# A change to a kernel

A Trainium2 kernel in Tile. Each change is traced through the code before it is run; then its result is given, and at the end why.

## The inputs

From the reference program:

~~~python
D_MODEL = 2048
BATCH = 1
SEQ = 256
DEPTH = 1
ATT_HEADS = 16
ATT_KV_HEADS = 2
HEAD_DIM = 64
ATT_WIDTH = ATT_HEADS * HEAD_DIM
KV_WIDTH = ATT_KV_HEADS * HEAD_DIM
GROUP = ATT_HEADS // ATT_KV_HEADS
WINDOW = 128
BLOCK = 128
ROT_DIM = HEAD_DIM // 4
ROPE_THETA = 500000.0
HG_HEADS = 8
HG_EXPAND = 128
HG_HEAD_V = 128
HG_F_WIDTH = HG_HEADS * HG_EXPAND
HG_V_WIDTH = HG_HEADS * HG_HEAD_V
CHUNK = 64
N_LB = DEPTH + 1
FFN_HIDDEN = ((8 * D_MODEL // 3 + 255) // 256) * 256
N_MOD = 6
IN_COLS = ATT_WIDTH + 2 * KV_WIDTH + 2 * HG_F_WIDTH + 2 * HG_V_WIDTH + 2 * D_MODEL
EPS = 1e-6
DEPTH_2 = 2
N_MIXERS = 2
GRID_W = 64
N_META = 16
NORM_EPS = 1e-6
ATTN_HEADS = 16
ATTN_KV_HEADS = 8
ATTN_GROUP = ATTN_HEADS // ATTN_KV_HEADS
ATTN_HEAD_DIM = 128
ATTN_WIDTH = ATTN_HEADS * ATTN_HEAD_DIM
ATTN_KV_WIDTH = ATTN_KV_HEADS * ATTN_HEAD_DIM
ATTN_IN = 2 * ATTN_WIDTH + 2 * ATTN_KV_WIDTH
Q_BLOCK = 128
ROPE_THETA_2 = 10000.0
ROPE_AXIS_DIM = ATTN_HEAD_DIM // 2
GLA_HEADS = 4
def setup_inputs(seed=0):
    out = dict(first_inputs(seed))
    for name, value in second_inputs(seed + 1).items():
        if name != "x":
            out[name + "_2"] = value
    return out
def setup_inputs(seed=0):
    import zlib
    import numpy as np
    out = dict(_drawn_inputs(seed))
    spreads = {}
    factors = {'hg_lower_bounds': 2.785,
     'attn_q_norm_2': 8.0,
     'attn_k_norm_2': 8.0,
     'gla_o_norm_2': 26.086,
     'post_norm_2': 2.746}
    for name, (base, spread) in spreads.items():
        noise = np.random.default_rng([zlib.crc32(name.encode()), seed]).standard_normal(out[name].shape)
        drawn = base * np.exp(spread * noise) if base else spread * noise
        out[name] = __import__('jax').numpy.asarray(drawn.astype(out[name].dtype))
    for name, factor in factors.items():
        out[name] = (out[name] * factor).astype(out[name].dtype)
    return out
~~~

## The kernel

This version passes the check below. Parts that the changes do not touch are left out, as marked.

~~~python
from contextlib import ExitStack
import concourse.bass as bass
import concourse.tile as tile
from concourse import mybir
from concourse._compat import with_exitstack
F32 = mybir.dt.float32
F32R = mybir.dt.float32r
I32 = mybir.dt.int32
U8 = mybir.dt.uint8
AF = mybir.ActivationFunctionType
ALU = mybir.AluOpType
AX = mybir.AxisListType
PSUM = bass.MemoryType.PSUM
D = 2048
S = 256
META = 16
T2 = S + META
KT = D // 128
HID = 5632
FGROUPS = [16, 16, 12]
CW = 1024
KG = [2, 2, 2, 2, 2, 2, 4]
KP = [2, 2, 2, 2, 2, 2, 2]
G1 = 28
GF = 6
G2 = 6
TF = S + 2
QSTEP = 2.0
KEYS2 = "k0 v0 k1 k2 v1 k3 k4 v2 k5 k6 v3 k7"
ORDER2 = [(t[0], int(t[1])) for t in KEYS2.split()]
_q, _r = 0, [("v", n) for n in range(8) if ("v", n) not in ORDER2] + [
    ("g", n) for n in range(16)]
for _i in range(48 - len(ORDER2)):
    if _q < 16 and _i >= _q * QSTEP:
        ORDER2.append(("q", _q))
        _q += 1
    else:
        ORDER2.append(_r.pop(0))
SEQ3 = "w0 v0 w1 v1 w2 g0 v2 w3 g1 v3 g2 g3"
ORDER3 = [("l", 0, 0)]
for _t in SEQ3.split():
    for _w, _n in dict(w=(("q", 2), ("k", 2)), v=(("v", 4),), g=(("g", 4),))[_t[0]]:
        ORDER3 += [(_w, int(_t[1]), _i) for _i in range(_n)]
NSLOT = 22
NT1 = 12
NT2 = 5
NRAW = 5
NADA = 5
C1 = 21
HG0 = 5
RATE0 = 0.01
LAG = 2
MID = ()
NHOLD = 5
NSPLIT = 3
AHEAD = 4.0
AHEADA = 3.0
SLACK = 1.0
HOP = dict(pe=0.2, dve=0.1, act=0.3)
RATES = (0.7, 0.55, 0.85, 0.2)
FORCE = 2.0
_VCOLS = {}
_n = 0
for _name, _w in [("c", 16), ("bada", 96), ("gpm", 16), ("gqm", 16), ("gpf", 16), ("gqf", 16),
                  ("hglb", 16), ("hgn", 1), ("pre", 32), ("post", 32), ("qn", 1), ("kn", 1),
                  ("gkb", 16), ("gon", 4), ("sink", 16)]:
    _VCOLS[_name] = (_n, _w)
    _n += _w
NVEC = _n
_FCOLS = {}
_n = 0
for _name, _w in [("ident", 128), ("ones", 128), ("perm1", 128), ("cos2", T2),
# ... lines 73 to 75 left out
NFC = _n
NUC = 7 * 64 + 128 + 64
def _tile_chunks(ap, nk):
    kc = nk if nk <= 8 else nk // 2
    return [ap[:, k0 * 128:(k0 + kc) * 128] for k0 in range(0, nk, kc)]
def _mod_flow():
    flow, j0 = [], 0
    for g, p in zip(KG, KP):
        pe = [("pe", j0, p, i) for i in range(4 * p)]
        dve = [("dve", s, j, half) for j in range(j0 + p, j0 + g) for s in range(2)
               for half in range(2)]
        at = [((i + 1.0) / len(l), n, x) for n, l in enumerate((dve, pe))
              for i, x in enumerate(l)]
        flow.append([x for _, _, x in sorted(at)])
        j0 += g
    return flow
# ... lines 92 to 114 left out
class Clock:
    def __init__(self):
        self.t = dict(pe=0.0, dve=0.0, act=0.0, dma=0.0)
        self.uses = {}
        self.end = 0.0
        self.table = None
    @staticmethod
    def span(ap):
        dims = list(ap.ap)
        p, lo = divmod(ap.offset, dims[0][0] or 1 << 30)
        return (ap.tensor.name, lo, lo + sum((n - 1) * s for s, n in dims[1:]) + 1, p,
                p + dims[0][1])
    def issue(self, key, cost, outs, ins):
        t = self.t[key]
        spans = [(self.span(o), True) for o in outs] + [(self.span(i), False) for i in ins]
        for (name, lo, hi, p, q), write in spans:
            for l, h, w, k, end, a, b in self.uses.get(name, ()):
                if l < hi and lo < h and a < q and p < b and (w or write):
                    t = max(t, end + (HOP.get(k, 0.0) if k != key else 0.0))
        end = t + cost
# ... lines 135 to 138 left out
        for (name, lo, hi, p, q), write in spans:
            u = [e for e in self.uses.get(name, ())
                 if e[4] > old and not (e[2] == write and e[3] == key and lo <= e[0]
                                        and e[1] <= hi and p <= e[5] and e[6] <= q)]
            u.append((lo, hi, write, key, end, p, q))
            self.uses[name] = u
        self.end = max(self.end, end)
    def follow(self, tile, before):
        ends = [e[4] for e in self.uses.pop(before, ())]
        if ends:
            self.uses[tile] = [(0, 1 << 30, True, None, max(ends), 0, 128)]
TABLES = {AF.Sigmoid: ("sig",), AF.Tanh: ("sig", "exp"), AF.Exp: ("exp",), AF.Ln: ("ln",),
          AF.Sin: ("sin",), AF.Sqrt: ("sqrt",)}
class Timed:
    def __init__(self, engine, clock, key, cost):
        self.engine, self.clock, self.key, self.cost = engine, clock, key, cost
    def __getattr__(self, name):
        f = getattr(self.engine, name)
        def issue(*args, **kw):
# ... lines 158 to 166 left out
            if self.key == "act":
                sets = TABLES.get(kw.get("func"))
                if sets and self.clock.table not in sets:
                    self.clock.table = sets[0]
                    cost += 1.28
# ... lines 172 to 176 left out
def body(ctx, tc, a, out, dbg=None):
    nc = tc.nc
    ctx.enter_context(tc.manual_schedule())
    cst = ctx.enter_context(tc.tile_pool(name="cst", bufs=1))
    wraw = ctx.enter_context(tc.tile_pool(name="wraw", bufs=NRAW))
    whp = ctx.enter_context(tc.tile_pool(name="whp", bufs=NSPLIT))
    wlp = ctx.enter_context(tc.tile_pool(name="wlp", bufs=NSPLIT))
    sm = ctx.enter_context(tc.tile_pool(name="sm", bufs=4))
    slp = ctx.enter_context(tc.tile_pool(name="slp", bufs=NSLOT))
    t1p = ctx.enter_context(tc.tile_pool(name="t1p", bufs=NT1))
    t2p = ctx.enter_context(tc.tile_pool(name="t2p", bufs=NT2))
    ps = ctx.enter_context(tc.tile_pool(name="ps", bufs=8, space=PSUM))
    rings = {}
    def taken(pool, n, tile):
        r = rings.setdefault(pool, [])
        r.append(tile.tensor.name)
        if len(r) > n:
            clock.follow(r[-1], r[-1 - n])
        return tile
    def bank(name):
        return ps.tile([128, 512], F32, tag="b", name=name)
    def slot(name, dt=F32):
        return slp.tile([128, 4 * T2], dt, tag="s", name=name)
    def slot4(name, dt=F32):
        return slot(name, dt)[:, :4 * S].rearrange("p (a t) -> p a t", a=4)
    def tiles(name, n, T, dt=F32):
        sl = {}
        class Lazy:
            def __getitem__(self, i):
                if i // 4 not in sl:
                    sl[i // 4] = slot(f"{name}{i // 4}", dt)
                return sl[i // 4][:, (i % 4) * T:(i % 4 + 1) * T]
            def two(self, i):
                return sl[i // 4][:, (i % 4) * T:(i % 4 + 2) * T].rearrange(
                    "p (a t) -> p a t", a=2)
        return Lazy()
    def t1(name="t1", T=S):
        return t1p.tile([128, T2], F32, tag="t", name=name)[:, :T]
    def t2(name="t2", n=2, T=S):
        return t2p.tile([128, 2 * T2], F32, tag="t", name=name)[:, :n * T].rearrange(
            "p (a t) -> p a t", a=n)
    def small(name, n):
        return sm.tile([128, n], F32, tag=name, name=name)
    clock = Clock()
    TE = Timed(nc.tensor, clock, "pe", lambda n, kw: n / 2400.0 * (
        4.0 if "lhsT" in kw and kw["lhsT"].dtype == F32 else 1.0) + 0.0025 if n > 16 else 0.11)
    VE = Timed(nc.vector, clock, "dve", lambda n, kw: max(0.07 + n / 960.0, 0.13))
    SE = Timed(nc.scalar, clock, "act", lambda n, kw: 0.1 + n / 1200.0)
    SY = Timed(nc.sync, clock, "dma", lambda n, kw: n * 512 / 390e3)
# ... lines 226 to 229 left out
    def dump(name, ap):
        if dbg and name in dbg:
            SY.dma_start(out=dbg[name], in_=ap)
    vec = cst.tile([128, NVEC], F32, name="vec")
    fc = cst.tile([128, NFC], F32, name="fc")
    uc = cst.tile([128, NUC], U8, name="uc")
# ... lines 236 to 238 left out
    def load_x():
        t = slot("x")
        SY.dma_start(out=t, in_=a["xt"][len(x) // 4])
        xs.append(t)
        x.extend(t[:, i * T2:(i + 1) * T2] for i in range(4))
    for _ in range(4):
        load_x()
    def V(name, i=0, n=1):
        o, w = _VCOLS[name]
        return vec[:, o + i:o + i + n]
    def C(name, i=0, n=None):
        o, w = _FCOLS[name]
        n = w - i if n is None else n
        return fc[:, o + i:o + i + n]
    ident = C("ident")
    ones = C("ones")
    identr = cst.tile([128, 128], F32R, name="identr")
    maskr = cst.tile([128, 2 * 128], F32R, name="maskr")
    hh = [cst.tile([128, T2], F32R, name=f"hh{k}") for k in range(KT)]
    hl = [cst.tile([128, T2], F32R, name=f"hl{k}") for k in range(KT)]
    mod = cst.tile([128, 6 * KT], F32, name="mod")
    ada2 = cst.tile([128, 1], F32, name="ada2")
    gcol = cst.tile([128, 4, KT], F32, name="gcol")
    r2 = cst.tile([128, T2], F32, name="r2")
    eps1 = cst.tile([128, 1], F32, name="eps1")
    spare1 = cst.tile([128, 1], F32, name="spare1")
# ... lines 265 to 268 left out
    def raw_tile(name):
        return taken("raw", NRAW, wraw.tile([128, CW], F32, tag="raw", name=name))
    def dma_chunks(upto):
        while ptr["dma"] < min(upto, len(plan)):
            i = ptr["dma"]
            n = plan[i].shape[1]
            raws[i] = raw_tile("raw")
            SY.dma_start(out=raws[i][:, :n], in_=plan[i])
            ptr["dma"] += 1
    def split_hi(upto):
        while ptr["hi"] < min(upto, len(plan)):
            i = ptr["hi"]
            n = plan[i].shape[1]
            dma_chunks(i + 1)
            wh = taken("wh", NSPLIT, whp.tile([128, CW], F32R, tag="wh", name="wh"))
            SE.copy(wh[:, :n], raws[i][:, :n])
            splits[i] = [wh, None]
            ptr["hi"] += 1
    def split_lo(upto):
        while ptr["lo"] < min(upto, len(plan)):
            i = ptr["lo"]
            n = plan[i].shape[1]
            split_hi(i + 1)
            wl = taken("wl", NSPLIT, wlp.tile([128, CW], F32R, tag="wl", name="wl"))
            tt(out=wl[:, :n], in0=raws.pop(i)[:, :n], in1=splits[i][0][:, :n].bitcast(F32),
               op=ALU.subtract)
            splits[i][1] = wl
            ptr["lo"] += 1
    def next_chunk():
        i = ptr["use"]
        ptr["use"] += 1
        split_lo(i + 1)
        split_hi(i + NSPLIT)
        return splits.pop(i)
    def later_chunks():
        i = ptr["use"]
        split_lo(i + NSPLIT - 1)
        split_hi(i + NSPLIT)
        dma_chunks(i + NSPLIT + 1)
    def mm3(o, wh, wl, xh, xl, first, last, skip=False):
        kw = dict(skip_group_check=True) if skip else {}
        TE.matmul(o, lhsT=wh, rhs=xh, start=first, stop=False, **kw)
        TE.matmul(o, lhsT=wh, rhs=xl, start=False, stop=False, **kw)
        TE.matmul(o, lhsT=wl, rhs=xh, start=False, stop=last, **kw)
    bg = []
    st_ = dict(quota=0.0, rate=0.0)
    def spawn(gen, name=None):
        bg.append([name, gen, clock.end])
    def advance(item):
        clock.end = 0.0
        try:
            next(item[1])
        except StopIteration:
            bg.remove(item)
            return True
        item[2] = clock.end
        return clock.end > 0.0
    def bg_step(count=True):
        t = clock.t
        end = t["pe"]
        ready = lambda: t["dve"] < end + AHEAD and t["act"] < end + AHEADA
        for item in list(bg):
            if not ready():
# ... lines 332 to 336 left out
        st_["quota"] = min(st_["quota"] + st_["rate"], 4.0)
        if st_["quota"] >= 1.0 and (ready() or st_["quota"] >= FORCE):
            st_["quota"] -= 1.0
            later_step()
    done = set()
    def until(*keys):
        while any(k not in done for k in keys):
            yield 0.0
    held = dict(n=0, most=NHOLD)
    def acquire(n):
        while held["n"] + n > held["most"]:
            yield 0.0
        held["n"] += n
    def release(n):
        held["n"] -= n
    def settle(cond):
        slack = SLACK
        while not cond():
            moved = False
            for item in list(bg):
                if item[2] <= clock.t["pe"] + slack:
                    moved = advance(item) or moved
                    if cond():
                        return
            if not moved:
                slack += 1.0
                assert slack < 99.0, "work that waits for itself"
    def finish(*names):
        settle(lambda: not any(b[0] in names for b in bg))
    kept = [0, 0]
    needs = {}
    def keep(n, m=0):
        kept[0] += n
        kept[1] += m
    def fits(n, m=0):
        return kept[0] + n <= NT1 - 1 and kept[1] + m <= NT2
    def space(n):
        while not fits(n):
            yield 0.0
        keep(n)
    def room(evac, n):
        return evac not in needs or fits(*needs[evac](n))
    wave = dict(left=0, most=0)
    done.add("r2")
    def last_tiles(one):
        for n in range(KT - 1):
            one(n, False)
        ready_sqrt()
        finish("y")
        one(KT - 1, True)
    def run(nk, hi, lo, T, evac, n, last=False):
        wave["most"] -= 1
        settle(lambda: wave["left"] <= max(wave["most"], 0))
        acc = bank("acc")
        kc = nk if nk <= 8 else nk // 2
        for k0 in range(0, nk, kc):
            wh, wl = next_chunk()
            for kk in range(kc):
# ... lines 395 to 397 left out
                if kk in MID:
                    bg_step(False)
            if last and k0 + kc == nk:
                return evac(n, acc[:, :T])
            later_chunks()
            if k0 + kc == nk:
                settle(lambda: "r2" in done and room(evac, n))
                clock.end = 0.0
                evac(n, acc[:, :T])
            bg_step()
    def newton(v, r, t):
        stt(out=t, in0=r, scalar=-0.5, in1=v, op0=ALU.mult, op1=ALU.mult)
        tt(out=t, in0=t, in1=r, op=ALU.mult)
        stt(out=r, in0=t, scalar=1.5, in1=r, op0=ALU.add, op1=ALU.mult)
    def rsqrt(v, r, t):
        ts(out=t.bitcast(I32), in0=v.bitcast(I32), scalar1=1, scalar2=None,
           op0=ALU.arith_shift_right)
        ts(out=r.bitcast(I32), in0=t.bitcast(I32), scalar1=-1, scalar2=0x5F3759DF,
           op0=ALU.mult, op1=ALU.add)
        for _ in range(3):
            newton(v, r, t)
    def blocks(T):
        return [(o, min(128, T - o)) for o in range(0, T, 128)]
    def mean_eps(v, src, T, w, width):
        nf = T // 128 * w
        ts(out=v[:, :nf], in0=src[:, :nf], scalar1=1.0 / width, scalar2=1e-6, op0=ALU.mult,
           op1=ALU.add)
        m = T % 128
        if m:
            ts(out=v[:m, nf:nf + w], in0=src[:m, nf:nf + w], scalar1=1.0 / width, scalar2=1e-6,
               op0=ALU.mult, op1=ALU.add)
    def row_sums(st, sq, T, first, last):
        for i, (o, m) in enumerate(blocks(T)):
            TE.matmul(st[:m, i:i + 1], lhsT=sq[:, o:o + m], rhs=ones[:, 0:1],
                             start=(first and i == 0), stop=last, skip_group_check=True)
    def ready_sqrt():
        act(out=spare1, in_=eps1, func=AF.Sqrt)
    def rstd_rows(st, T, width, root=True):
        bl = blocks(T)
        n, m = len(bl), T % 128
        v, r, w = small("rv", 4), small("rr", 4), small("rw", 4)
        parts = [(128, slice(0, T // 128))] + ([(m, slice(n - 1, n))] if m else [])
# ... lines 440 to 458 left out
    def rstd_sums(accs, T, width, root=True):
        st = bank("st")
        for i, acc in enumerate(accs):
            row_sums(st, acc, T, i == 0, i == len(accs) - 1)
        return rstd_rows(st, T, width, root)
    def now(gen):
        while True:
            try:
                next(gen)
            except StopIteration as e:
                return e.value
    def head_sums(qt, i, nh, sq, T):
        for b, (o, m) in enumerate(blocks(T)):
            c = b * nh + i
            TE.matmul(qt[:m, c:c + 1], lhsT=sq[:, o:o + m], rhs=ones[:, 0:1], start=True,
                      stop=True)
    def rstd_tokens(qt, nh, T):
        n = len(blocks(T)) * nh
        v, r, w = small("hv", 24), small("hr", 24), small("hw", 24)
        if T % 128:
            VE.memset(v[:, :n], 1.0)
        mean_eps(v, qt, T, nh, 128)
        rsqrt(v[:, :n], r[:, :n], w[:, :n])
        return r
    def by_heads(r, nh, T):
        bk = bank("rbk")
        for i, (o, m) in enumerate(blocks(T)):
            TE.transpose(bk[:nh, o:o + m], r[:m, i * nh:(i + 1) * nh], ident[:m, :m])
        c = t1("rc", T)[:nh]
        SE.copy(c, bk[:nh, :T])
        return c
    def pair(hi, lo, t, scale=None):
        if scale is None:
            SE.copy(hi, t)
        else:
            SE.mul(hi, t, scale)
        yield 0.0
        pair_lo(hi, lo, t, scale)
        yield 0.34
    def pair_lo(hi, lo, t, scale=None):
        if scale is None:
            tt(out=lo, in0=t, in1=hi.bitcast(F32), op=ALU.subtract)
        else:
            stt(out=lo, in0=t, scalar=scale, in1=hi.bitcast(F32), op0=ALU.mult, op1=ALU.subtract)
    ada_raw = []
    ada_todo = []
    def modv(s, j, n=1):
        return mod[:, s * KT + j:s * KT + j + n]
    def ada_load():
        if ada_todo and len(ada_raw) < NADA:
            raw = slot("araw")[:, :CW]
            SY.dma_start(out=raw, in_=a["w_mod"][ptr["mod"]])
            ptr["mod"] += 1
            ada_raw.append((ada_todo.pop(0), raw))
    units = {}
    def ada_use():
        piece, raw = ada_raw.pop(0)
        if piece[0] == "dve":
            later_piece(*piece[1:], raw)
            return None
        _, j0, g, i = piece
        if i == 0:
            units[j0] = bank("ada")
        w, nq, kn = (128, 2, 4) if g == 1 else (g * 64, 4, 4 // g)
        for kk in range(kn):
            k = i * kn + kk
            for q in range(nq):
                TE.matmul(units[j0][32 * q:32 * q + 32, :w],
                          lhsT=V("c", k).to_broadcast([128, 32]),
                          rhs=raw[:, (kk * nq + q) * w:(kk * nq + q + 1) * w],
                          start=(k == 0), stop=(k == KT - 1), skip_group_check=True)
        return ada_columns(j0, g) if i == 4 * g - 1 else None
    def ada_columns(j0, g):
        w, n = (128, 64) if g == 1 else (g * 64, 128)
# ... lines 533 to 550 left out
    def later_load():
        if later_todo:
            s, j, half = later_todo.pop(0)
            raw = raw_tile("araw")
            SY.dma_start(out=raw, in_=a["w_adat"][(s - 2) * KT + j, :,
                                                       half * CW:(half + 1) * CW])
            later_raw.append((s, j, half, raw))
    def later_use():
        later_piece(*later_raw.pop(0))
    def later_piece(s, j, half, raw):
        m = modv(s, j)
        stt(out=raw, in0=raw, scalar=1.0, in1=cb[half], op0=ALU.mult, op1=ALU.mult,
            accum_out=ada2[:, half:half + 1] if half == 0 else m)
        if half == 0:
            return
        stt(out=m, in0=m, scalar=ada2[:, 0:1], in1=V("bada", s * KT + j), op0=ALU.add,
            op1=ALU.add)
        g = {1: (0, "gpm", 1.0), 2: (1, "gqm", 0.0), 4: (2, "gpf", 1.0), 5: (3, "gqf", 0.0)}.get(s)
        if g is not None:
            stt(out=gcol[:, g[0], j:j + 1], in0=m, scalar=g[2], in1=V(g[1], j), op0=ALU.add,
                op1=ALU.mult)
    def c_rows():
        cb.extend(slot("cb")[:, :CW] for _ in range(2))
        for i in range(2):
            SY.dma_start(out=cb[i], in_=a["c"][i * CW:(i + 1) * CW].partition_broadcast(128))
    def later_sets(*sets):
        later_todo.extend((s, j, h) for s in sets for j in range(KT) for h in range(2))
    def later_step():
        cost = 0.0
        if later_raw:
            later_use()
            cost = 1.3
        later_load()
        return cost
    def later_finish():
        while later_todo or later_raw:
            later_step()
    def shift_columns():
        for j in range(KT):
            SE.copy(hh[j][:, S:TF], modv(3, j).to_broadcast([128, 2]))
        yield 0.0
        for j in range(KT):
            tt(out=hl[j][:, S:TF], in0=modv(3, j).to_broadcast([128, 2]),
               in1=hh[j][:, S:TF].bitcast(F32), op=ALU.subtract)
            if j % 4 == 3:
                yield 0.3
    R = slice(META, T2)
    P = [slot4(f"P{g}") for g in range(2)]
# ... lines 599 to 602 left out
    def to_tokens(t, dst, key=None):
        vt = bank("vt")
        for b in range(2):
            TE.transpose(vt[:, b * 128:(b + 1) * 128], t[:, b * 128:(b + 1) * 128], ident)
        SE.copy(dst, vt[:, :256].rearrange("p (b d) -> p b d", b=2))
        done.add(key)
        yield 0.0
    def first_place(n):
        if n >= 24:
            n -= 24
            return pair_of(qr, n), aq_pair(n)
        kind, g = ((0, 0), (0, 1), (1, 0), (2, 0), (1, 1), (2, 1))[n // 4]
        i = n % 4
        t = (P, qh, ih)[kind][g][:, i:i + 2]
        return t, (f_pair, q_pair, i_pair)[kind](g, i, t)
    def pair_of(tl, n):
        tl[n]
        return tl.two(n)
    def f_pair(g, i, t):
        yield 0.0
        act(out=t, in_=t, func=AF.Sigmoid)
        done.add(("f", g, i))
        yield 0.0
    def q_pair(g, i, t):
        yield 0.0
        th = t2("th")
        act(out=th, in_=t, func=AF.Tanh, scale=0.5)
        yield 0.0
        stt(out=t, in0=th, scalar=1.0, in1=t, op0=ALU.add, op1=ALU.mult)
        done.add(("q", g, i))
        yield 0.6
    def i_pair(g, i, t):
        yield 0.0
        if i == 0:
            vtok[g] = slot(f"vtok{g}")[:, :1024].rearrange("p (h b d) -> p h b d", h=4, b=2)
        yield from to_tokens(t[:, 0], vtok[g][:, i], None)
        yield from to_tokens(t[:, 1], vtok[g][:, i + 1], ("i", g, i))
    def aq_pair(n):
        yield 0.0
        yield from rope1(n, qr[n], qr[n])
        yield from rope1(n + 1, qr[n + 1], qr[n + 1])
    hgn2 = cst.tile([128, 1], F32, name="hgn2")
    gon2 = cst.tile([128, 4], F32, name="gon2")
    hpi = cst.tile([128, 1], F32, name="hpi")
    lbt = cst.tile([128, 5, 8], F32, name="lbt")
    def later_constants():
        for i in range(0, NUC, 256):
            n = min(256, NUC - i)
            t = t1("mask")
            nc.scalar.dma_start(out=t[:, :n], in_=a["uc"][:, i:i + n])
            nc.gpsimd.tensor_copy(uc[:, i:i + n], t[:, :n])
        t = t1("mask")
        nc.scalar.dma_start(out=t, in_=a["amask"])
        SE.copy(maskr, t)
        SE.copy(identr, ident)
        ts(out=hgn2, in0=V("hgn"), scalar1=0.5, scalar2=None, op0=ALU.mult)
        ts(out=gon2, in0=V("gon", 0, 4), scalar1=0.5, scalar2=None, op0=ALU.mult)
        VE.memset(hpi, 1.5707963267948966)
        a0, a1 = V("hglb", 0, 8), V("hglb", 8, 8)
        tt(out=lbt[:, 0], in0=a0, in1=a1, op=ALU.max)
        tt(out=lbt[:, 1], in0=a0, in1=lbt[:, 0], op=ALU.subtract)
        tt(out=lbt[:, 2], in0=a1, in1=lbt[:, 0], op=ALU.subtract)
        act(out=lbt[:, 1:3], in_=lbt[:, 1:3], func=AF.Exp)
        tt(out=lbt[:, 3], in0=lbt[:, 1], in1=lbt[:, 2], op=ALU.add)
        VE.reciprocal(out=lbt[:, 3], in_=lbt[:, 3])
        tt(out=lbt[:, 3], in0=lbt[:, 3], in1=lbt[:, 1], op=ALU.mult)
        ts(out=lbt[:, 4], in0=lbt[:, 3], scalar1=-1.0, scalar2=1.0, op0=ALU.mult, op1=ALU.add)
    akv = slot4("akv")
    kr, vat, cos1, sin1 = (akv[:, i] for i in range(4))
    def angles():
        ang, trn = t1("ang"), t1("trn")
        posi = t1("posi").bitcast(I32)
        nc.scalar.dma_start(out=posi, in_=a["pos"].partition_broadcast(128))
        yield 0.0
        VE.tensor_copy(ang, posi)
        ts(out=ang, in0=ang, scalar1=C("invf"), scalar2=None, op0=ALU.mult)
        ts(out=trn, in0=ang, scalar1=0.15915494309189535, scalar2=12582912.0, op0=ALU.mult,
           op1=ALU.add)
        ts(out=trn, in0=trn, scalar1=12582912.0, scalar2=None, op0=ALU.subtract)
        yield 0.8
        for part in (6.25, 0.033203125, -1.7817820413520692e-05):
            stt(out=ang, in0=trn, scalar=-part, in1=ang, op0=ALU.mult, op1=ALU.add)
        ts(out=ang, in0=ang, scalar1=3.1415925, scalar2=-3.1415925, op0=ALU.min, op1=ALU.max)
        stt(out=trn, in0=ang, scalar=-1.0, in1=ang, op0=ALU.mult, op1=ALU.max)
        yield 1.6
        act(out=sin1, in_=ang, func=AF.Sin)
        act(out=cos1, in_=trn, func=AF.Sin, scale=-1.0, bias=hpi)
        done.add("angles")
        yield 0.0
    H1 = (lambda k: hh[k][:, :S]), (lambda k: hl[k][:, :S])
    def win(evac, n):
        run(KT, H1[0], H1[1], S, evac, n)
    ohh, ohl = tiles("ohh", 8, S, F32R), tiles("ohl", 8, S, F32R)
    oah, oal = tiles("oah", 8, S, F32R), tiles("oal", 8, S, F32R)
    def hgrn(g):
        if g:
            yield from until(("hgrn", g - 1))
        yield from until(*[(kind, g, i) for kind in "fqi" for i in (0, 2)])
        yield from acquire(2)
        Pg, q = P[g], qh[g]
        for i in range(4):
            n = g * 4 + i
            ts(out=Pg[:, i], in0=Pg[:, i], scalar1=lbt[:, 4, n:n + 1], scalar2=lbt[:, 3, n:n + 1],
               op0=ALU.mult, op1=ALU.add)
        key = slot4("key")
        S0 = slot("S0")[:, :1024].rearrange("p (h b t) -> p h b t", h=4, b=2)
        nc.gpsimd.memset(S0, 0.0)
        yield 0.8
        act(out=key, in_=Pg, func=AF.Copy, scale=-1.0, bias=1.0)
        act(out=Pg, in_=Pg, func=AF.Ln)
        dump(f"logf{g}", Pg)
        yield 0.0
        S8 = S0.rearrange("p h b t -> p (h b) t")
        def own_scores():
            out_ = []
            for pr in range(2):
                sb = bank("hgs")
                for i in range(4):
                    hd, b = pr * 2 + i // 2, i % 2
                    sl = slice(b * 128, (b + 1) * 128)
                    TE.matmul(sb[:, i * 128:(i + 1) * 128], lhsT=key[:, hd, sl],
                                     rhs=q[:, hd, sl], start=True, stop=True)
                out_.append(sb)
            return out_
        def put_own(banks):
            m = uc[:, 448:576].unsqueeze(1).to_broadcast([128, 4, 128])
            for pr, sb in enumerate(banks):
                VE.copy_predicated(S8[:, pr * 4:pr * 4 + 4], m,
                                          sb.rearrange("p (a t) -> p a t", a=4))
        def scores(R, h):
            sb = bank("hgs")
            for hd in range(4):
                for b in range(2):
                    t = R[:, hd, b * 128:(b + 1) * 128]
                    i = hd * 2 + b
                    TE.matmul(
                        sb[:, i * 64:(i + 1) * 64].rearrange("p (n h) -> p n h", h=h), lhsT=t,
                        rhs=t.rearrange("p (n two h) -> p n two h", two=2, h=h)[:, :, 1, :],
                        start=True, stop=True)
            return sb
        def put(lev, sb):
            h = 1 << lev
            n = 64 // h
            m = uc[:, lev * 64:(lev + 1) * 64].rearrange("p (n h) -> p n h", h=h)
            VE.copy_predicated(
                S8.rearrange("p a (n two h) -> p a n two h", two=2, h=h)[:, :, :, 1, :],
                m.unsqueeze(1).to_broadcast([128, 8, n, h]),
                sb.rearrange("p (a n h) -> p a n h", a=8, h=h))
# ... lines 751 to 784 left out
        SX = key.rearrange("p a t -> p (a t)")[:, :512].rearrange("p (h t) -> p h t", h=4)
# ... lines 786 to 818 left out
        ohs[g] = o_
        done.add(("hgrn", g))
    ohs = {}
    def hg_gate(hd, t):
        while hd // 4 not in ohs:
            yield 0.0
        stt(out=t, in0=t, scalar=1.0, in1=ohs[hd // 4][:, hd % 4], op0=ALU.add, op1=ALU.mult)
        yield 0.34
        yield from pair(ohh[hd], ohl[hd], t, hgn2)
    def rope1(n, t, dst):
        yield from until("angles")
        pq = bank("pq")
        TE.matmul(pq[:, :S], lhsT=C("perm1"), rhs=t, start=True, stop=True)
        u = t1()
        tt(out=u, in0=pq[:, :S], in1=sin1, op=ALU.mult)
        tt(out=t, in0=t, in1=cos1, op=ALU.mult)
        tt(out=dst, in0=t, in1=u, op=ALU.add)
        done.add(("rope", n))
        yield 1.0
    def evac_rope1(n, p):
        t = t1()
        SE.copy(t, p)
        spawn(rope1(n, t, qr[n] if n < 8 else kr), "rope")
    def evac_av(n, p):
        t = t1()
        SE.copy(t, p)
        spawn(to_tokens(t, vat.rearrange("p (b d) -> p b d", b=2), "vat"), "rope")
    att = dict(live=0, done=0)
    def two(name, tb):
        if tb:
            return t2(name, 2, 256)
        return t1(name).rearrange("p (a t) -> p a t", a=2)
    def attend1(g, jq):
        yield from until("vat", ("rope", 8), ("rope", 2 * jq), ("rope", 2 * jq + 1))
        while att["live"] >= 2:
            yield 0.0
# ... lines 855 to 924 left out
        att["live"] -= 1
        att["done"] += 1
        yield 0.7
    def evac_gh(n, p):
        t = t1("gh")
        act(out=t, in_=p, func=AF.Tanh, scale=0.5)
        spawn(hg_gate(n, t), "hg")
    st = bank("st")
    for k in range(KT):
        sq = t1()
        act(out=sq, in_=x[k][:, R], func=AF.Square)
        TE.matmul(st[:, :S], lhsT=ones, rhs=sq, start=(k == 0), stop=(k == KT - 1))
    rbs, v, w = t1("rbs"), t1("rv"), t1("rw")
    ts(out=v, in0=st[:, :S], scalar1=1.0 / D, scalar2=1e-6, op0=ALU.mult, op1=ALU.add)
    rsqrt(v, rbs, w)
    flow = _mod_flow()
    ada_todo += [x for f in flow for x in f]
    def first_h(k):
        hf = hfs[k] = t1("hf")
        stt(out=hf, in0=x[k][:, R], scalar=gcol[:, 0, k:k + 1], in1=rbs, op0=ALU.mult,
            op1=ALU.mult)
        act(out=hh[k][:, :S], in_=hf, func=AF.Identity, bias=modv(0, k))
    def first_lo(k):
        stt(out=hl[k][:, :S], in0=hfs.pop(k), scalar=modv(0, k), in1=hh[k][:, :S].bitcast(F32),
            op0=ALU.add, op1=ALU.subtract)
    hfs = {}
    n0 = len(flow[0])
    for _ in range(n0):
        ada_load()
    dma_chunks(1)
    for i in range(n0):
        u = ada_use()
        if i >= 2:
            ada_load()
        if i == n0 - 2:
            dma_chunks(3)
    next(u)
    split_lo(1)
    now(u)
    for _ in range(4):
        ada_load()
    dma_chunks(4)
    for k in range(KG[0]):
        first_h(k)
    for k in range(KG[0]):
        first_lo(k)
    ends = [G1 * sum(KG[:i + 1]) // 8 - LAG for i in range(len(KG) - 1)]
    due = [(e, sum(len(f) for f in flow[:i + 2])) for i, e in enumerate(ends)]
    used, want, at, fins = n0, float(n0), 0, []
    k0 = 0
    for gi, g in enumerate(KG):
        m = 8 // g
        nch = G1 // m
        last = gi == len(KG) - 1
        for c in range(nch):
            wh, wl = next_chunk()
            banks = []
            for i in range(m):
# ... lines 983 to 985 left out
                for kk in range(g):
                    ks = slice((i * g + kk) * 128, (i * g + kk + 1) * 128)
                    mm3(o, wh[:, ks], wl[:, ks], hh[k0 + kk][:, :S], hl[k0 + kk][:, :S],
                        kk == 0 and i % 2 == 0, kk == g - 1, skip=True)
            if c == nch - LAG and not last:
                for f in fins:
                    now(f)
                del fins[:]
                for k in range(k0 + g, k0 + g + KG[gi + 1]):
                    first_h(k)
            if c == nch - 1 and not last:
                for k in range(k0 + g, k0 + g + KG[gi + 1]):
                    first_lo(k)
            later_chunks()
            for i, p in enumerate(banks):
# ... lines 1001 to 1003 left out
                    SE.copy(dst, p)
                else:
                    tt(out=dst, in0=p, in1=dst, op=ALU.add)
                if last:
                    spawn(then, "first")
            at += 1
            want += max([(n - want) / (e - at + 1.0) for e, n in due if e >= at], default=0.0)
            while used < int(want + 1e-6):
                u = ada_use()
                ada_load()
                used += 1
                if u:
                    fins.append(u)
                    next(u)
            if at == 1:
                c_rows()
                ada_load()
                ada_load()
            if last and c == 0:
                later_sets(2, 4, 3)
                st_["rate"] = RATE0
            if last and c == nch - HG0:
                spawn(hgrn(0), "hg")
            if at == C1:
                later_constants()
            if at == C1 + 1:
                spawn(angles(), "ang")
            if at > C1:
                bg_step()
        k0 += g
    st_["rate"] = RATES[0]
    spawn(hgrn(1), "hg")
    for n in range(G1 - 24, 9):
        win(evac_rope1, n)
    win(evac_av, 0)
    for g in range(2):
        for jq in range(4):
            spawn(attend1(g, jq), "att")
    gat = tiles("gat", 2 * KT, S)
    def evac_gate(n, p):
        act(out=gat[n], in_=p, func=AF.Tanh, scale=0.5)
    def proj(n):
        y2 = []
        for oph, opl in ((oah, oal), (ohh, ohl)):
            wh, wl = next_chunk()
            yb = bank("yp")
            for k in range(8):
                ks = slice(k * 128, (k + 1) * 128)
                mm3(yb[:, :S], wh[:, ks], wl[:, ks], oph[k], opl[k], k == 0, k == 7)
            y2.append(yb[:, :S])
            later_chunks()
            if len(y2) == 1:
                ta = t1()
                stt(out=ta, in0=gat[2 * n], scalar=1.0, in1=y2[0], op0=ALU.add, op1=ALU.mult)
                bg_step()
            else:
                tb = t1()
                stt(out=tb, in0=gat[2 * n + 1], scalar=1.0, in1=y2[1], op0=ALU.add, op1=ALU.mult)
                tt(out=ta, in0=ta, in1=tb, op=ALU.add)
                spawn(pair(H1[0](n), H1[1](n), ta, 0.5), "pair")
                bg_step()
    for n in range(28):
        if n == 12:
            settle(lambda: 0 in ohs)
        if n == 20:
            settle(lambda: att["done"] == 8)
        win(evac_gate, n)
    for n in range(8):
        settle(lambda: len(ohs) == 2)
        win(evac_gh, n)
    for n in range(28, 32):
# ... lines 1075 to 1083 left out
    def add_sq(acc, sq):
        if acc.tensor.name not in done:
            done.add(acc.tensor.name)
            VE.tensor_copy(acc, sq)
        else:
            tt(out=acc, in0=acc, in1=sq, op=ALU.add)
        yield 0.34
    def evac_y(y, accs, T, col):
        def evac(n, p):
            sq = accs[1] if n == KT - 1 else t1("sq", T)
            act(out=sq, in_=p, func=AF.Square)
            SE.mul(y[n], p, col(n))
            if n < KT - 1:
                spawn(add_sq(accs[0], sq), "y")
        return evac
    def residual(rb, y, T, col, k):
        t0 = T2 - T
        t = t1("u", T)
        tt(out=t, in0=rb[:, :T], in1=y[k], op=ALU.mult)
        if col is None:
            tt(out=x[k][:, t0:], in0=t, in1=x[k][:, t0:], op=ALU.add)
        else:
            stt(out=x[k][:, t0:], in0=t, scalar=col(k), in1=x[k][:, t0:], op0=ALU.mult,
                op1=ALU.add)
    def next_layer(y, yacc, Ty, ycol, Tx, xcol, G, T, evac):
# ... lines 1109 to 1113 left out
        def begin(k):
            if k >= KT:
                return
            residual(rb, y, Ty, ycol, k)
            if k:
                SE.mul(hh[k][:, :Tx], x[k][:, t0:], xcol(k))
            else:
                ts(out=hh[k][:, :Tx], in0=x[k][:, t0:], scalar1=xcol(k), scalar2=None,
                   op0=ALU.mult)
                begin_lo(k)
            sqs[k] = t1("sq", Tx)
            act(out=sqs[k], in_=x[k][:, t0:], func=AF.Square)
        def begin_lo(k):
            if k < KT:
                pair_lo(hh[k][:, :Tx], hl[k][:, :Tx], x[k][:, t0:], xcol(k))
# ... lines 1129 to 1131 left out
        for k in range(KT):
# ... lines 1133 to 1135 left out
            if k == 0:
                for w, v in ((wh, h), (wl, h), (wh, l)):
                    for o, ks in tiles_:
                        TE.matmul(o, lhsT=w[:, ks], rhs=v, start=w is wh and v is h, stop=False)
            else:
                for o, ks in tiles_:
# ... lines 1142 to 1147 left out
        def norm():
# ... lines 1149 to 1153 left out
            SE.copy(r2[:, :Tx], rx[:, :Tx])
            done.add("r2")
            yield 0.0
            for g in range(G):
# ... lines 1158 to 1161 left out
                yield 0.0
        done.remove("r2")
        wave.update(left=G, most=G + 1)
        spawn(norm(), "norm")
    finish("pair")
    st_["rate"] = RATES[2]
    y, yacc = tiles("y", KT, S), [t1("yacc"), t1("yacc")]
    def out_tile(n, last):
        if n in (2, 5, 8, 11):
            load_x()
        run(KT, H1[0], H1[1], S, evac_y(y, yacc, S, lambda n: gcol[:, 1, n:n + 1]), n, last)
        if n == KT - 5:
            later_finish()
            spawn(shift_columns(), "y")
    last_tiles(out_tile)
    ffc = cst.tile([128, 88], F32, name="ffc")
    ffs = {}
    zz = {}
    def evac_ff(n, p):
        j, up = n // 2, n % 2
        cc = ffc[:, n:n + 1]
        VE.tensor_copy(cc, p[:, S:S + 1])
        t = t1("t")
        tt(out=t, in0=p[:, :S], in1=r2[:, :S], op=ALU.mult)
        spawn(ff_up(j, t, cc, zz["h"], zz["l"]) if up else ff_gate(j, t, cc), "ff")
        return 0.45
    def ff_gate(j, t, cc):
        m = t1("m")
        act(out=m, in_=t, func=AF.Sigmoid, bias=cc)
        yield 0.0
        stt(out=m, in0=t, scalar=cc, in1=m, op0=ALU.add, op1=ALU.mult)
        ffs[j] = m
        yield 0.34
    def ff_up(j, t, cc, zh, zl):
        while j not in ffs:
            yield 0.0
        stt(out=t, in0=t, scalar=cc, in1=ffs.pop(j), op0=ALU.add, op1=ALU.mult)
        yield 0.34
        yield from pair(zh[j], zl[j], t)
    H2 = (lambda k: hh[k][:, :TF]), (lambda k: hl[k][:, :TF])
    y2, yacc2 = tiles("y", KT, S), [t1("yacc"), t1("yacc")]
    def evac_part(gi):
        def evac(n, p):
            if gi == 0:
                SE.copy(y2[n], p)
            else:
                tt(out=y2[n], in0=p, in1=y2[n], op=ALU.add)
            if gi == len(FGROUPS) - 1:
                if n == KT - 1:
                    tt(out=yacc2[1], in0=y2[n], in1=y2[n], op=ALU.mult)
                else:
                    spawn(y2_sq(n), "y")
            return 0.34 * min(gi, 1)
        return evac
    def y2_sq(n):
        sq = t1("sq")
        act(out=sq, in_=y2[n], func=AF.Square)
        yield 0.0
        yield from add_sq(yacc2[0], sq)
    for gi, gn in enumerate(FGROUPS):
        zz["h"], zz["l"] = tiles("zh", gn, S, F32R), tiles("zl", gn, S, F32R)
        n0 = 0
        if gi == 0:
            next_layer(y, yacc, S, None, S, lambda k: gcol[:, 2, k:k + 1], GF, TF, evac_ff)
            dump("x1", x[5])
            later_sets(5)
            st_["rate"] = RATES[3]
            n0 = GF
        for n in range(n0, 2 * gn):
            run(KT, H2[0], H2[1], TF, evac_ff, n)
        finish("ff")
        zh, zl = zz["h"], zz["l"]
        if gi == len(FGROUPS) - 1:
            later_finish()
        def part_tile(n, last):
            run(gn, lambda k: zh[k], lambda k: zl[k], S, evac_part(gi), n, last)
        if gi < len(FGROUPS) - 1:
            for n in range(KT):
                part_tile(n, False)
        else:
            last_tiles(part_tile)
    T = T2
    tbs = blocks(T)
    HA = (lambda k: hh[k]), (lambda k: hl[k])
# ... lines 1246 to 1250 left out
    def scaled(name, p, r=slice(0, T2)):
        t = t1(name, p.shape[1])
        tt(out=t, in0=p, in1=r2[:, r], op=ALU.mult)
        return t
    def turned(t, u):
        for i in range(4):
            o, s = 32 * i, 32 * (i ^ 1)
            SY.dma_start(out=u[o:o + 32], in_=t[s:s + 32])
    def rope2(t, u, dst):
        tt(out=u, in0=u, in1=C("sin2"), op=ALU.mult)
        tt(out=t, in0=t, in1=C("cos2"), op=ALU.mult)
        tt(out=dst, in0=t, in1=u, op=ALU.add)
    def ready_head(p, norm):
        t = scaled("rt", p)
        sq = t1("sq", T)
        act(out=sq, in_=t, func=AF.Square)
        SE.mul(t, t, norm)
        u = t1("ru", T)
        turned(t, u)
        return t, sq, u
    def key_head(n, t, sq, u):
# ... lines 1272 to 1279 left out
        keep(-3)
        done.add(("key", n))
        yield 1.05
        if n < 7:
            return
        yield from until(*[("key", i) for i in range(8)])
        r = rstd_tokens(ssb["k"], 8, T)
        release(1)
# ... lines 1288 to 1290 left out
        for i in range(8):
# ... lines 1292 to 1294 left out
            tt(out=kk2[i], in0=rb[:, :T], in1=kk2[i], op=ALU.mult)
            done.add(("kk2", i))
            yield 0.35
    def evac_k2(n, p):
        spawn(key_head(n, *ready_head(p, V("kn"))), "kv")
    def value_head(n, t):
        vt = bank("vt")
        for b, (o, m) in enumerate(tbs):
            TE.transpose(vt[:m, b * 128:(b + 1) * 128], t[:, o:o + m], ident)
        for b, (o, m) in enumerate(tbs):
            SE.copy(vt2[b][:m, n, :], vt[:m, b * 128:(b + 1) * 128])
        keep(-1)
        done.add(("v2", n))
        yield 0.0
    def evac_v2(n, p):
        spawn(value_head(n, scaled("rt", p)), "kv")
    pbs = blocks(2 * T)
    pairs2 = {}
    def query_pair(j, t, sq, u):
# ... lines 1314 to 1328 left out
        yield 0.0
        yield from until(("kk2", j))
        yield from space(5)
        mx = small("mx2", 20).rearrange("p (c b) -> p c b", c=4)
        pts = []
        for bs in ((0, 1, 2), (3, 4)):
            yield from acquire(len(bs))
            scs = {}
            for b in bs:
# ... lines 1338 to 1348 left out
            for b in bs:
# ... lines 1350 to 1353 left out
                pts.append(p)
            release(len(bs))
            yield 0.0
        keep(0, -1)
# ... lines 1358 to 1392 left out
    def evac_q2(n, p):
        j, i = divmod(n, 2)
        if i == 0:
            pairs2[j] = [t2(c, 2, T) for c in ("qp", "qs", "qu")]
        t, sq, u = pairs2[j]
        tt(out=t[:, i], in0=p, in1=r2, op=ALU.mult)
        act(out=sq[:, i], in_=t[:, i], func=AF.Square)
        SE.mul(t[:, i], t[:, i], V("qn"))
        turned(t[:, i], u[:, i])
        if i:
            spawn(query_pair(j, *pairs2.pop(j)), "at")
    oph, opl = tiles("oph", 16, T, F32R), tiles("opl", 16, T, F32R)
    def evac_g2(n, p):
        g = scaled("g", p)
        t = t1("gt", T)
        act(out=t, in_=g, func=AF.Tanh, scale=0.5)
        spawn(gate_head(n, g, t), "gate")
        return 0.35
    def gate_head(n, g, t):
        yield 0.0
        stt(out=t, in0=t, scalar=1.0, in1=g, op0=ALU.add, op1=ALU.mult)
        keep(-1)
        yield 0.35
        while n not in oo:
            yield 0.0
        tt(out=t, in0=t, in1=oo.pop(n), op=ALU.mult)
        yield 0.35
        yield from pair(oph[n], opl[n], t, 0.5)
        keep(-1)
# ... lines 1422 to 1425 left out
    def evac_seq(i, p):
        f, n = seq[i]
        a, b = need[f](n)
        keep(a, min(b, 3))
        return f(n, p)
# ... lines 1431 to 1440 left out
    HR = (lambda k: hh[k][:, R]), (lambda k: hl[k][:, R])
# ... lines 1442 to 1448 left out
    def gla_gates(hd):
        if hd:
            yield from until(("gates", hd - 1))
        N = slot("N").rearrange("p (a t) -> p a t", a=4)
        E = slot("E").rearrange("p (a t) -> p a t", a=4)
# ... lines 1454 to 1473 left out
    def gla_scores(hd):
        while hd not in Ns:
            yield 0.0
        N = Ns.pop(hd)
# ... lines 1478 to 1524 left out
        for h in (64, 128):
# ... lines 1526 to 1532 left out
            LU = slot("LU")[:, :1024].rearrange("p (a t) -> p a t", a=8)
            L, U = LU[:, 0:4], LU[:, 4:8]
# ... lines 1535 to 1574 left out
        SS = slot("SS")[:, :3 * S].rearrange("p (a t) -> p a t", a=3)
# ... lines 1576 to 1630 left out
    def evac_lr(_, p):
        tt(out=lr, in0=p, in1=r2, op=ALU.mult)
        for hd in range(4):
            spawn(gla_gates(hd), "gates")
        return 0.35
# ... lines 1636 to 1650 left out
    def evac_gv(i, p):
        hd, n = divmod(i, 4)
        spawn(gla_value(hd, n, scaled("vt", p)), f"go{hd}")
        if n == 3:
            spawn(gla_out(hd), f"go{hd}")
        return 0.35
    def evac_go(n, p):
        spawn(gla_gate(n, scaled("g", p, R)), "gate")
        return 0.35
    def gla_gate(n, g):
        t = t1("gt")
        act(out=t, in_=g, func=AF.Tanh, scale=0.5)
        yield 0.0
        stt(out=t, in0=t, scalar=1.0, in1=g, op0=ALU.add, op1=ALU.mult)
        yield 0.34
        while n // 4 not in gouts:
            yield 0.0
        tt(out=t, in0=t, in1=gouts[n // 4][:, n % 4], op=ALU.mult)
        yield 0.34
        yield from pair(gph[n], gpl[n], t, gon2[:, n % 4:n % 4 + 1])
# ... lines 1671 to 1684 left out
    def x_pair(k):
        return xs[k // 4][:, k % 4 * T2:(k % 4 + 2) * T2].rearrange(
            "p (a t) -> p a t", a=2)[:, :, R]
# ... lines 1688 to 1690 left out
    def sum_x(k):
        sums[k] = bank("sum").rearrange("p (a t) -> p a t", a=2)
        TE.matmul(sums[k], lhsT=ident, rhs=x_pair(k), start=True, stop=False)
# ... lines 1694 to 1712 left out
def _pack(np, w, cols):
    K = w.shape[0]
    kt = K // 128
    v = w.reshape(kt, 128, w.shape[1])
    out = np.zeros((len(cols), 128, kt, 128), w.dtype)
    for i, c in enumerate(cols):
        for dst, src, n in c:
            out[i, :, :, dst:dst + n] = v[:, :, src:src + n].transpose(1, 0, 2)
    return out.reshape(len(cols), 128, kt * 128)
def _wave(np, w, cols):
    kt, g = w.shape[0] // 128, len(cols)
    return _pack(np, w, cols).reshape(g, 128, kt, 128).transpose(2, 1, 0, 3).reshape(
        kt, 128, g * 128)
def _full(start, n):
    return [[(0, start + i * 128, 128)] for i in range(n)]
# ... lines 1728 to 1836 left out
def kernel(**inputs):
# ... lines 1838 to 1843 left out
    aps = {n: nc.dram_tensor(f"in_{n}", v.shape, _mybir.dt.from_np(v.dtype),
                             kind="ExternalInput").ap() for n, v in arrays.items()}
    out = nc.dram_tensor("out_t", (D, S), F32, kind="ExternalOutput").ap()
# ... lines 1847 to 1851 left out
~~~

## The check

Each version is built for the chip and then run in the instruction-level simulator with its race detector on. The run must end, and the outputs must be finite and agree with the reference within bounds. A version can fail by a data race, a semaphore race, a deadlock, NaN or inf, wrong values, a read of memory that it has not written, or a refusal by the build. The simulator fills memory that was never written with NaN and refuses most reads of bytes that still belong to an earlier tile. Tile gives a tile its slot at its first write; tiles of one tag take their slots in the order in which the code first writes them, while other ready work may be reordered; a deadlock over slots is found when the kernel is built.

## Change 1, to the kernel above

~~~diff
--- before.py
+++ after.py
@@ -20,7 +20,7 @@
 FGROUPS = [16, 16, 12]
 CW = 1024
 KG = [2, 2, 2, 2, 2, 2, 4]
-KP = [2, 2, 2, 2, 2, 2, 2]
+KP = [2, 2, 2, 2, 2, 2, 4]
 G1 = 28
 GF = 6
 G2 = 6
@@ -45,7 +45,7 @@
 NT1 = 12
 NT2 = 5
 NRAW = 5
-NADA = 5
+NADA = 4
 C1 = 21
 HG0 = 5
 RATE0 = 0.01
@@ -504,8 +504,8 @@
     ada_todo = []
     def modv(s, j, n=1):
         return mod[:, s * KT + j:s * KT + j + n]
-    def ada_load():
-        if ada_todo and len(ada_raw) < NADA:
+    def ada_load(most=NADA):
+        if ada_todo and len(ada_raw) < most:
             raw = slot("araw")[:, :CW]
             SY.dma_start(out=raw, in_=a["w_mod"][ptr["mod"]])
             ptr["mod"] += 1
@@ -653,6 +653,8 @@
             nc.gpsimd.tensor_copy(uc[:, i:i + n], t[:, :n])
         t = t1("mask")
         nc.scalar.dma_start(out=t, in_=a["amask"])
+        for _ in range(6):
+            yield 0.0
         SE.copy(maskr, t)
         SE.copy(identr, ident)
         ts(out=hgn2, in0=V("hgn"), scalar1=0.5, scalar2=None, op0=ALU.mult)
@@ -950,7 +952,7 @@
     hfs = {}
     n0 = len(flow[0])
     for _ in range(n0):
-        ada_load()
+        ada_load(n0)
     dma_chunks(1)
     for i in range(n0):
         u = ada_use()
@@ -1025,7 +1027,7 @@
             if last and c == nch - HG0:
                 spawn(hgrn(0), "hg")
             if at == C1:
-                later_constants()
+                spawn(later_constants(), "ang")
             if at == C1 + 1:
                 spawn(angles(), "ang")
             if at > C1:
~~~

### Trace

1. The hunks, in order.
 - `KP` last entry 2→4: the ada pieces of the last group, PSUM tile `units[12]`, the layout of `w_mod`.
 - `NADA` 5→4: how many `araw` tiles (tag "s", 22 slots) are queued.
 - `ada_load(most=NADA)`: the cap becomes an argument.
 - `later_constants` gains six `yield 0.0` after the `amask` DMA. It becomes a generator; the writes of `maskr`, `identr`, `hgn2`, `gon2`, `hpi` and `lbt` move behind those yields.
 - Prologue `ada_load(n0)`.
 - `later_constants()` becomes `spawn(later_constants(), "ang")` at `at == C1`.

2. `KP`. For the last group, g = 4 and p = 4, so `pe` has 16 pieces and `dve` none. Before there were 8 + 2·2·2 = 16, so the flow length stays 6·8 + 16 = 64. In `ada_use`, g = 4 gives w = 256, nq = 4, kn = 1, k = i. The operands are `raw[:, q*256:(q+1)*256]`, ending at 1024 = CW. The output is 32 partitions by 256 fp32, 1 KiB in one bank. Each quadrant q has its own accumulation group, with start at k = 0 and stop at k = 15. The Trainium skill's PSUM page has the written bits cleared per bank and quadrant, so the four starts do not disturb each other. The columns total 4·256 = 1024 = 2 sets · 4 j · 128. `i == 4*g-1` fires at 15. `ada_columns` and the host packing are left out. The visible formulas cover g = 4.

3. Does `units[12]` hold its bank longer and starve the 8 banks? Before, the 8 PE pieces were sorted by (i+1)/len among 8 DVE pieces, so they already spread over all 16 positions. The lifetime is nearly the same.

4. Are `gcol` and `mod` for k = 12..15 ready at `first_h`? `ends[5]` = 28·12//8 − 2 = 40, with `due` count 64. At `at` = 40, `want` += (64−want)/1, so `used` = 64 and the generator is in `fins`. Group 5's chunk c = 5 starts with `at` = 40 and runs `now(f)` before `first_h`. The order holds on the visible lines.

5. Slots in the prologue. n0 = 8, so `ada_load(8)` queues 8 `araw` tiles; with 4 x slots that is 12 of 22. Uses: i = 0 →7, 1 →6, 2 →5 (cap 4, no load), 3 →4, 4 →3 then 4, and so on to i = 7 →4. The order of `ada_todo` and `ptr["mod"]` is kept. Afterwards at most 4 are queued, one fewer than before. No slot shortage arises here.

6. With no DVE piece left in `flow`, `cb` is read only by the later sets, and `c_rows` at `at == 1` precedes them.

7. The mask tile. The last `t1("mask")` stays live over the yields, from 12 "t" slots. `rbs`, two to four `hf` tiles and the three tiles of `angles` share them, about 9 in all. This fits.

8. Now the readers of what moved. `maskr`, `identr`, `lbt` and `hgn2` are wanted by `hgrn` and later work. `hgrn(0)` is spawned at `c == nch - HG0`, c = 9 of the last group, near `at` = 52, some 30 steps later. These are far enough away.

9. `hpi` has a nearer reader: `act(out=cos1, in_=trn, func=AF.Sin, scale=-1.0, bias=hpi)` in `angles`. The only printed write is `VE.memset(hpi, 1.5707963267948966)` in `later_constants`. Previously that call ran whole at `at` = 21, before `angles` was spawned at 22. What orders them now? `angles` waits on no key before that `act`; there is no `until` in it. The shared name "ang" is used only by `finish`, and orders nothing.

10. Count the advances. `later_constants`: advance 1 issues the mask DMAs and stops at yield 1; advances 2 to 6 stop at yields 2 to 6; advance 7 writes `hpi`. `angles`: advance 1 issues the `pos` DMA; advance 2 ends at `yield 0.8`; advance 3 at `yield 1.6`; advance 4 issues both `act`s. At `at` = 21, `at > C1` is false, so no `bg_step` runs. At 22 `angles` is spawned, then the first `bg_step` walks `list(bg)` with both in it.

11. Could the walk give `later_constants` three more advances than `angles`? Part of `bg_step` is left out. What is visible is one pass over `list(bg)` with a readiness test. An item blocked in `until` yields for ever, so repeating an idle item within one pass would not end. One advance per pass is the natural reading.

12. Could `item[2]` hold `angles` back? At spawn it is `clock.end`, which may include prefetched DMA. That of `angles` is at most about one chunk later, so perhaps one step of lag. A chunk takes 24 matmuls of 256 columns, about 2.6 us, plus ada matmuls; DMA traffic of one weight chunk plus about 1.5 ada pieces at 1.34 us each gives about 3.4 us. After the evacuation DVE stands near PE + 0.8. Advance 2 adds four ops of 0.34 us, to PE + 2.2; advance 3 adds five, to PE + 2.5. Both end before the next step. So advance 4 falls at step 4 or 5, against step 7 for the memset.

13. Consequence. The `act` with `bias=hpi` is issued before any write to `hpi`. The dependency tracker can order only a write already recorded; the later memset merely comes after this read. Nothing lifts the memset ahead. `hpi` is a fresh `cst` tile, whose bytes are NaN or unwritten. The bias would make `cos1` NaN, and `cos1` enters every `rope1`, but the unwritten read is met first.

14. Weighing. The ada changes close on counts, subject to unseen packing. The read of `hpi` by `angles` three advances before its write is the leading fault. The doubt is the unseen part of `bg_step`, which might space the two differently. The forecast is a read of never-written memory at the cosine activation.

Verdict before the run: it reads memory that it has not written, or goes out of bounds (chance of passing: 14 in 100).

### Result

The version read memory that it had not written, or went out of bounds.

~~~text
RuntimeError: Attempt to read data for sbuf tensor hpi_146 (id: 61) accessed memory that's uninitialized
~~~

## Trying a fix

Steps 9 to 13 found it: `hpi_146` is the bias of the cosine `act`, issued at advance 4 of `angles`, while its memset waits for advance 7. A memset beside the allocation precedes every reader; a key likewise guards `lbt` and the constants written with it.

~~~diff
--- before.py
+++ after.py
@@ -645,4 +645,5 @@
     gon2 = cst.tile([128, 4], F32, name="gon2")
     hpi = cst.tile([128, 1], F32, name="hpi")
+    VE.memset(hpi, 1.5707963267948966)
     lbt = cst.tile([128, 5, 8], F32, name="lbt")
     def later_constants():
@@ -660,5 +661,4 @@
         ts(out=hgn2, in0=V("hgn"), scalar1=0.5, scalar2=None, op0=ALU.mult)
         ts(out=gon2, in0=V("gon", 0, 4), scalar1=0.5, scalar2=None, op0=ALU.mult)
-        VE.memset(hpi, 1.5707963267948966)
         a0, a1 = V("hglb", 0, 8), V("hglb", 8, 8)
         tt(out=lbt[:, 0], in0=a0, in1=a1, op=ALU.max)
@@ -670,4 +670,5 @@
         tt(out=lbt[:, 3], in0=lbt[:, 3], in1=lbt[:, 1], op=ALU.mult)
         ts(out=lbt[:, 4], in0=lbt[:, 3], scalar1=-1.0, scalar2=1.0, op0=ALU.mult, op1=ALU.add)
+        done.add("const")
     akv = slot4("akv")
     kr, vat, cos1, sin1 = (akv[:, i] for i in range(4))
@@ -700,5 +701,5 @@
         if g:
             yield from until(("hgrn", g - 1))
-        yield from until(*[(kind, g, i) for kind in "fqi" for i in (0, 2)])
+        yield from until("const", *[(kind, g, i) for kind in "fqi" for i in (0, 2)])
         yield from acquire(2)
         Pg, q = P[g], qh[g]
@@ -852,5 +853,5 @@
         return t1(name).rearrange("p (a t) -> p a t", a=2)
     def attend1(g, jq):
-        yield from until("vat", ("rope", 8), ("rope", 2 * jq), ("rope", 2 * jq + 1))
+        yield from until("const", "vat", ("rope", 8), ("rope", 2 * jq), ("rope", 2 * jq + 1))
         while att["live"] >= 2:
             yield 0.0
~~~

The memset now runs at the definition, before any generator exists, so the cosine's bias is always written. The six yields stay. The key adds waits only on a generator that depends on no other work, so it cannot close a cycle. The held mask tile sees about five later "t" tiles, under 12. The remaining risk is the left-out packing and `ada_columns` for the last group of four, whose error the first failure could have hidden. Chance of passing: 85 in 100.

The patched version passed the check.

The pass confirms that `hpi` is now written before the cosine reads it, with `KP` and `NADA` kept; the patched version was not run on a chip. The patch cures the fault. It gives up only the deferral of the `hpi` memset. The waits on `"const"` in `hgrn` and `attend1` had no failing run of their own, so neither is proven necessary. Printed lines of `hgrn` read `lbt`; what `attend1` reads of these constants is in lines left out, so its wait rests on lines that are not shown. `hg_gate` needs no key, since it waits for `ohs`.

## Why change 1 failed

The deciding rule comes from the code and the message: a generator's instructions exist only once it is advanced, so a write issued later cannot be tracked as one that an earlier read depends on. Before the change, the plain call `later_constants()` at `at == C1` ran whole before `angles` was spawned.

A chip would be harmed: by the code, the cosine would take whatever bytes its bias tile held, and `cos1` feeds every `rope1`. That is not run.

The trace in hindsight. The forecast before the run was right. Step 9 found the unguarded read and step 10 decided it by counting advances. Steps 11 and 12 rested on the left-out part of `bg_step` and on an estimated engine lead; the failure shows that the activation came first, though the exact spacing stays unprinted. The failing run stopped before its outputs could be compared, so it did not settle steps 2 and 4. The patched version keeps the `KP` and `NADA` changes and passes, so neither change breaks the check.

To carry over. When a setup function that ran whole becomes a spawned generator, list every tile that it writes, those before its first yield too, since nothing in it runs until it is first advanced. For each reader, find what makes it wait, such as a done-key, or count the advances of both. A constant that needs no input can be written where it is allocated.
